# Transformer stack with attention, retention, SSD and recurrent mixers and gated FFNs

A Trainium2 kernel in raw Bass, and a series of changes to it. Each change is traced through the code, then its result is given.

The kernel runs FFN and mixer layers over a `[1024, 512]` residual that stays in SBUF as eight tiles `X`. The large weight products go through `linear` and `linear_tok`, which multiply high and low float32r halves of weights and activations into PSUM banks taken from `LIN`; each finished bank goes to a drain generator placed on `bg`. Python code builds one instruction list per engine, and `tick` interleaves the drains, attention, retention and recurrence with the matmuls according to modelled queue times. Every `op` returns a token (queue, semaphore, count), and `wait` inserts a semaphore wait for each token that is not `None` and that no earlier wait of the same queue covers. Scratch tiles in `SC` and banks in `LIN` and `MB` are handed out with the tokens of their last users, so that the next user waits for them.

## The inputs

The reference program's inputs, by name, type and shape:

~~~text
x: float32 [1, 512, 1024]
ffn1_norm: float32 [2, 1024]
ffn1_w_gate: float32 [2, 1024, 2816]
ffn1_w_up: float32 [2, 1024, 2816]
ffn1_w_down: float32 [2, 2816, 1024]
mix_norm: float32 [2, 1024]
w_in: float32 [2, 1024, 7680]
a_q_norm: float32 [2, 64]
a_k_norm: float32 [2, 64]
a_lambda_q1: float32 [2, 64]
a_lambda_k1: float32 [2, 64]
a_lambda_q2: float32 [2, 64]
a_lambda_k2: float32 [2, 64]
a_subln: float32 [2, 128]
b_q_norm: float32 [2, 64]
b_k_norm: float32 [2, 64]
b_rel_bias: float32 [2, 8, 320]
c_out_norm: float32 [2, 4, 128]
w_branch_a: float32 [2, 512, 1024]
w_branch_b: float32 [2, 512, 1024]
w_branch_c: float32 [2, 512, 1024]
w_out: float32 [2, 1024, 1024]
ffn2_norm: float32 [2, 1024]
ffn2_w_gate: float32 [2, 1024, 2816]
ffn2_w_up: float32 [2, 1024, 2816]
ffn2_w_down: float32 [2, 2816, 1024]
norm_mix_2: float32 [1, 1024]
w_in_2: float32 [1, 1024, 4104]
ssd_conv_w_2: float32 [1, 4, 1024]
ssd_conv_b_2: float32 [1, 1024]
ssd_dt_bias_2: float32 [1, 8]
ssd_a_log_2: float32 [1, 8]
ssd_d_2: float32 [1, 8]
ssd_norm_2: float32 [1, 512]
lru_conv_w_2: float32 [1, 4, 512]
lru_conv_b_2: float32 [1, 512]
lru_wa_2: float32 [1, 8, 64, 64]
lru_ba_2: float32 [1, 512]
lru_wx_2: float32 [1, 8, 64, 64]
lru_bx_2: float32 [1, 512]
lru_lambda_2: float32 [1, 512]
w_out_2: float32 [1, 1536, 1024]
norm_ffn_2: float32 [1, 1024]
w_gate_2: float32 [1, 1024, 2816]
w_up_2: float32 [1, 1024, 2816]
w_down_2: float32 [1, 2816, 1024]
norm_final_2: float32 [1024]
~~~

## The kernel

This version passes the check below. Parts that the changes do not touch are left out, as marked.

~~~python
import math
import numpy as np
import concourse.bass as bass
from concourse import mybir
from concourse.alu_op_type import AluOpType as ALU
F32 = mybir.dt.float32
F32R = mybir.dt.float32r
ACT = mybir.ActivationFunctionType
P = 128
T = 512
D = 1024
KD = 8
FT = 22
NEG = -1.0e30
KC = 4
RAW = 4
SPLIT = 3
NSC = 10
LEAD = 0.0
CALM = 3.0
RATES = [1.0, 1.0, 1.0, 1.0, 1.5]
VEC = {}
def vec_layout():
    at, out = 0, {}
    names = []
    for l in range(2):
        names += [(f"n1_{l}", 8), (f"nm_{l}", 8), (f"n2_{l}", 8), (f"aq_{l}", 1), (f"ak_{l}", 1), (f"bq_{l}", 1),
                  (f"bk_{l}", 1), (f"sub_{l}", 1), (f"co_{l}", 4)]
    names += [("nm2", 8), ("nf2", 8), ("fin", 8), ("cw", 32), ("cb", 8), ("dsk", 4), ("sn", 4), ("lcw", 16),
              ("lcb", 4), ("ba", 4), ("bx", 4), ("lam", 4), ("dtb", 8), ("alog", 8)]
    for n, k in names:
        out[n] = (at, k)
        at += k
    return out, at
VEC, NVEC = vec_layout()
NCONST = 5 * 128 + 2 * 512
EVERYWHERE = (ACT.Copy, ACT.Square, ACT.Abs)
def width(ap):
    n = 1
    for x in ap.shape[1:]:
        n *= x
    return n
def cost(ap):
    return 0.06 + width(ap) / 950.0
class Queue:
    def __init__(self, name, sem, ends):
        self.name, self.sem, self.n, self.items, self.seen = name, sem, 0, [], {}
        self.t, self.ends = 0.0, ends
    def wait(self, toks):
        for t in toks:
            if t is None:
                continue
            key, sem, v = t
            self.t = max(self.t, self.ends.get((key, v), 0.0) + 0.1)
            if self.seen.get(key, 0) < v:
                self.seen[key] = v
                self.items.append((0, sem, v))
    def run(self, fn, cost=0.0):
        self.t += cost
        self.items.append((1, fn, None))
    def op(self, fn, cost=0.1):
        self.n += 1
        self.t += cost
        self.ends[(self.name, self.n)] = self.t
        self.items.append((2, fn, self.sem))
        return (self.name, self.sem, self.n)
    def last(self):
        return (self.name, self.sem, self.n) if self.n else None
# ... lines 69 to 76 left out
class Slots:
    def __init__(self, aps):
        self.free = [(a, []) for a in aps]
    def get(self):
        return self.free.pop(0)
    def put(self, ap, toks):
        self.free.append((ap, list(toks)))
class Program:
    def __init__(self, nc, dram, plan):
        self.nc, self.d, self.plan, self.dry = nc, dram, plan, plan is None
        self.rec = []
        self.bg = []
        self.credit = 0.0
        tag = "d" if self.dry else "k"
        self.sems = []
        if self.dry:
            mk = lambda n: None
        else:
            mk = lambda n: nc.alloc_semaphore(n)
        self.ends = {}
        self.afunc = None
        self.PE = Queue("pe", mk("s_pe"), self.ends)
        self.V = Queue("dve", mk("s_dve"), self.ends)
        self.A = Queue("act", mk("s_act"), self.ends)
        self.G = Queue("pool", mk("s_pool"), self.ends)
        self.S = Queue("sp", mk("s_sp"), self.ends)
        self.rawsem = [mk(f"s_raw{i}") for i in range(RAW)]
        self.ldsem = mk("s_ld")
        self.nld = 0
        self.tsem = [mk(f"s_t{i}") for i in range(2)]
# ... lines 107 to 115 left out
    def sb(self, name, cols, dt=F32, at=None):
        off = self.off if at is None else at
        t = self.nc.alloc_sbuf_tensor_at(f"{self.tag}_{name}", [P, cols], dt, offset=off)
        if at is None:
            self.off += (cols * 4 + 31) // 32 * 32
        return t
    def tt(self, w, out, a, b, op, q=None):
        q = q or self.V
        q.wait(w)
        return q.op(lambda e: e.tensor_tensor(out, a, b, op), cost(out))
    def ts(self, w, out, a, s1, s2, op0, op1=ALU.bypass):
        self.V.wait(w)
        if s2 is None:
            return self.V.op(lambda e: e.tensor_scalar(out, a, s1, None, op0), cost(out))
        return self.V.op(lambda e: e.tensor_scalar(out, a, s1, s2, op0, op1), cost(out))
    def stt(self, w, out, a, s, b, op0, op1):
        self.V.wait(w)
        return self.V.op(lambda e: e.scalar_tensor_tensor(out=out, in0=a, scalar=s, in1=b, op0=op0, op1=op1), cost(out))
    def ttr(self, w, out, a, b, op0, op1, init, acc):
        self.V.wait(w)
        return self.V.op(lambda e: e.tensor_tensor_reduce(out, a, b, 1.0, init, op0, op1, acc), cost(out))
    def cpv(self, w, out, a):
        self.V.wait(w)
        return self.V.op(lambda e: e.tensor_copy(out, a), cost(out))
    def rcp(self, w, out, a):
        self.V.wait(w)
        return self.V.op(lambda e: e.reciprocal(out, a), cost(out))
    def ms(self, w, out, v):
        self.V.wait(w)
        return self.V.op(lambda e: e.memset(out, v))
    def ac(self, w, out, a, f, bias=0.0, scale=1.0, accum=None):
        c = 0.1 + width(out) / 1200.0
        if f not in EVERYWHERE and f != self.afunc:
            self.afunc = f
            c += 1.28
        self.A.wait(w)
        if accum is not None:
            return self.A.op(lambda e: e.activation(out, a, f, bias=bias, scale=scale, accum_out=accum), c + 0.1)
        return self.A.op(lambda e: e.activation(out, a, f, bias=bias, scale=scale), c)
    def mm(self, w, out, l, r, start, stop, inc=False):
        self.PE.wait(w)
        fn = lambda e: e.matmul(out, l, r, start=start, stop=stop, skip_group_check=True)
        c = width(r) / 2400.0 * (1 if l.dtype == F32R else 4)
        return self.PE.op(fn, c) if inc else self.PE.run(fn, c)
    def tr(self, w, out, a, ident, inc=False):
        self.PE.wait(w)
        fn = lambda e: e.transpose(out, a, ident)
        return self.PE.op(fn, 0.11) if inc else self.PE.run(fn, 0.11)
    def load(self, out, src, w=()):
        self.nld += 1
        self.G.wait(w)
        sem = self.ldsem
        self.G.run(lambda e: e.dma_start(out, src).then_inc(sem, 16))
    def load_t(self, i, out, src, w):
        self.ntl[i] += 1
        self.G.wait(w)
        sem = self.tsem[i]
        self.G.run(lambda e: e.dma_start(out, src).then_inc(sem, 16))
        return (f"t{i}", sem, 16 * self.ntl[i])
    def chunk(self, name, l, r0, kt, c0, nc_):
# ... lines 176 to 197 left out
    def release(self, i, tok):
        self.rel[i] = tok
    def _dma(self, i):
# ... lines 201 to 205 left out
        sem = self.rawsem[i % RAW]
        self.S.run(lambda e: e.dma_start(dst, src).then_inc(sem, 16))
    def _split(self, i):
        _, _, _, kt, _, n = self.plan[i]
# ... lines 210 to 220 left out
    def tick(self, n=1):
        for _ in range(n):
            for g in list(self.bg):
                try:
                    next(g)
                except StopIteration:
                    self.bg.remove(g)
    def quantum(self, rate):
        self.credit += rate
        while self.credit >= 1.0:
            self.credit -= 1.0
            self.tick()
    def ready(self, toks, slack=0.0):
        due = max([self.ends.get((t[0], t[2]), 0.0) for t in toks if t is not None] + [0.0])
        while due > self.PE.t + slack:
            yield
    def calm(self):
        while max(self.V.t, self.A.t) > self.PE.t + CALM:
            yield
    def bank(self, toks):
        b, fb = yield from self.wait_slot(self.MB)
        yield from self.ready(fb + toks, LEAD)
        return b, fb
    def bare(self):
        t = self.PE.t
        self.tick()
        if self.PE.t == t:
            self.PE.t += 0.3
    def until(self, ready):
        n = 0
        while not ready():
            self.bare()
            n += 1
            assert n < 10000
    def flush(self):
        while self.bg:
            self.bare()
    def take(self, slots):
        n = 0
        while not slots.free:
            self.bare()
            n += 1
            assert n < 10000
        return slots.get()
    def linear(self, name, l, r0, kts, c0, ncols, act, drain, rate=1, kc=KC):
        t = 0
        for g in range(0, ncols, 256):
            nt = min(256, ncols - g) // P
            banks = [self.take(self.LIN) for _ in range(nt)]
            done = [None] * nt
            k0 = 0
            while k0 < kts:
                kt = min(kc if nt == 2 else 2 * kc, kts - k0)
                i, wh, wl, th, tl = self.chunk(name, l, r0 + k0 * P, kt, c0 + g, nt * P)
                for m in range(nt):
                    b, fr = banks[m]
                    for k in range(kt):
                        xh, xl, t1, t2 = act(k0 + k)
                        lh, ll = wh[:, k, m * P:(m + 1) * P], wl[:, k, m * P:(m + 1) * P]
                        first, end = k0 + k == 0, k0 + k == kts - 1
                        self.mm(fr + [th, t1], b, lh, xh, first, False)
                        self.mm([t2], b, lh, xl, False, False)
                        last = k == kt - 1
                        tok = self.mm([tl], b, ll, xh, False, end, inc=last)
                        if k % 2 and not last:
                            self.quantum(rate)
                    done[m] = tok
                    if m < nt - 1:
                        self.quantum(rate)
                self.release(i, done[-1])
                k0 += kt
                if k0 < kts:
                    self.quantum(rate)
            for m in range(nt):
                self.bg.append(drain(t + m, banks[m][0], done[m]))
            t += nt
            self.quantum(rate)
    def linear_tok(self, name, l, c0, act, drain, rate=1):
        banks = [self.take(self.LIN) for _ in range(4)]
        done = [None] * 4
        for k0 in range(0, KD, 2):
            i, wh, wl, th, tl = self.chunk(name, l, k0 * P, 2, c0, 512)
            for m in range(4):
                b, fr = banks[m]
                for k in range(2):
                    xh, xl, t1, t2 = act(k0 + k)
                    first, end = k0 + k == 0, k0 + k == KD - 1
                    s = slice(m * P, (m + 1) * P)
                    self.mm(fr + [th, t1], b, xh[:, s], wh[:, k, :], first, False)
                    self.mm([t2], b, xl[:, s], wh[:, k, :], False, False)
                    tok = self.mm([tl], b, xh[:, s], wl[:, k, :], False, end, inc=(k == 1))
                done[m] = tok
                if m < 3:
                    self.quantum(rate)
            self.release(i, done[3])
            if k0 < KD - 2:
                self.quantum(rate)
        for m in range(4):
            self.bg.append(drain(m, banks[m][0], done[m]))
        self.quantum(rate)
    def rstd(self, w, bank, scale, eps, r=None):
        m, fm = yield from self.wait_slot(self.SC)
        fr = []
        if r is None:
            r, fr = yield from self.wait_slot(self.SC)
        t0 = self.ts(list(w) + fm, m, bank, scale, eps, ALU.mult, ALU.add)
        t1 = self.ac([t0] + fr, r, m, ACT.Ln)
# ... lines 328 to 352 left out
    def norm_r(self, n):
# ... lines 354 to 357 left out
        for _ in range(n):
            yield
        b, fb = (yield from self.bank([acc])) if n else (yield from self.wait_slot(self.MB))
        t = self.mm(fb + [acc, self.t_const], b, self.ones, self.ACC, True, True, inc=True)
        self.acc_free = [t]
# ... lines 363 to 368 left out
    def norm_x(self, gname):
        self.xt = [None] * KD
        pe = self.PE.last()
        g0 = VEC[gname][0]
        def run():
            yield from self.norm_r(3)
            held = None
            for k in range(KD + 1):
                if k < KD:
                    s, fs = yield from self.wait_slot(self.SC)
                    t0 = self.stt([self.r_tok, self.xtok[k]] + fs, s, self.X[k], self.vec[:, g0 + k:g0 + k + 1], self.R,
                                  ALU.mult, ALU.mult)
                    self.xread[k] = [t0]
                    th = self.ac([t0, pe], self.XH[k], s, ACT.Copy)
                if held:
                    sp, hp = held
                    tl_ = self.tt([hp], self.XL[k - 1], sp, self.XH[k - 1].bitcast(F32), ALU.subtract)
                    self.xt[k - 1] = (hp, tl_)
                    self.SC.put(sp, [tl_])
                if k < KD:
                    held = (s, th)
                    yield from self.calm()
            self.normed = True
        self.normed = False
        self.bg.append(run())
    def uact(self, k):
        return self.UH[k], self.UL[k], self.ut[k][0], self.ut[k][1]
    def xact(self, k):
        return self.XH[k], self.XL[k], self.xt[k][0], self.xt[k][1]
    def split_to(self, w, src, h, lo, free=()):
        t1 = self.ac(list(w) + list(free), h, src, ACT.Copy)
        t2 = self.tt([t1] + list(free), lo, src, h.bitcast(F32), ALU.subtract)
        return t1, t2
    def ffn(self, l, wg, wu, wd, gname, scale, base, nextg):
        G = self.sb(f"G{base}", 24 * T, F32R, at=self.phase)
        gh = [G[:, (2 * i) * T:(2 * i + 1) * T] for i in range(12)]
        gl = [G[:, (2 * i + 1) * T:(2 * i + 2) * T] for i in range(12)]
        self.norm_x(gname)
        start = self.marks()
        gt = [None] * 12
        gfree = [start] * 12
        for f0, fn in ((0, 12), (12, 10)):
            for j in range(0, fn, 2):
                sil = {}
                early = f0 + j == 0
                def dgate(m, bank, tok, sil=sil, early=early):
                    s, fs = yield from self.wait_slot(self.SC)
                    if early:
                        while self.r_tok is None:
                            yield
                        t0 = self.tt([tok, self.r_tok] + fs, s, bank, self.R, ALU.mult)
                        self.LIN.put(bank, [t0])
                        t = self.ac([t0], s, s, ACT.Silu)
                    else:
                        t = self.ac([tok] + fs, s, bank, ACT.Silu)
                        self.LIN.put(bank, [t])
                    sil[m] = (s, t)
                def dup(m, bank, tok, j=j, sil=sil, early=early):
                    while m not in sil:
                        yield
                    s, t = sil[m]
                    t2 = self.tt([t, tok], s, bank, s, ALU.mult)
                    self.LIN.put(bank, [t2])
                    if early:
                        t2 = self.tt([t2, self.r_tok], s, s, self.R, ALU.mult)
                    a, b = self.split_to([t2], s, gh[j + m], gl[j + m], gfree[j + m])
                    gt[j + m] = (a, b)
                    self.SC.put(s, [b])
                c = (f0 + j) * P
                act = self.uact if early else self.xact
                self.linear(wg, l, 0, KD, c, 256, act, dgate)
                self.linear(wu, l, 0, KD, c, 256, act, dup)
                if early:
                    self.until(lambda: self.normed)
            self.flush()
            last_half = f0 > 0
            def ddown(m, bank, tok):
                t = self.stt([tok, self.xtok[m]] + self.xread[m], self.X[m], bank, scale, self.X[m], ALU.mult, ALU.add)
                self.LIN.put(bank, [t])
                self.xtok[m] = t
                self.xread[m] = []
                if last_half:
                    self.whole_x(m, t, nextg, start)
                return
                yield
            self.linear(wd, l, f0 * P, fn, 0, D, lambda k: (gh[k], gl[k], gt[k][0], gt[k][1]), ddown)
            gfree = [[self.PE.last()]] * 12
        self.flush()
    def marks(self):
        return [q.last() for q in (self.PE, self.V, self.A)]
    def attend(self, heads, comps, q, k, v, dv, tab, finish, lam=None):
# ... lines 460 to 464 left out
        for i in range(len(items) + 7):
            if i - 6 >= 0 and i - 6 < len(items):
                h, qb, c = items[i - 6]
                d = st[i - 6]
                if "tp" in d:
# ... lines 470 to 479 left out
                    if qb == 3:
                        if h % per == 0:
                            out = yield from self.wait_slot(self.MB)
                        ob, fo = out
                        yield from self.ready(copies[h] + fo, LEAD)
# ... lines 485 to 559 left out
    def wait_slot(self, slots):
        n = 0
        while not slots.free:
            yield
            n += 1
            assert n < 10000
        return slots.get()
    def small(self):
        self.smi = (self.smi + 1) % 16
        return self.smi * 4
    def qk_norm(self, bank, tok, gcol, dst, rope, dtok, free, early=False):
        if early:
            while self.r_tok is None:
# ... lines 573 to 576 left out
        self.LIN.put(bank, [tc])
        s, fs = yield from self.wait_slot(self.SC)
        t = self.ac([tc] + fs, s, dst, ACT.Square)
        yield
# ... lines 581 to 591 left out
        dtok.append(t)
    def rotate(self, dst, t):
        b, fb = yield from self.bank([t])
        t0 = self.mm(fb + [t, self.t_const], b, self.perm, dst, True, True, inc=True)
        yield
        s, fs = yield from self.wait_slot(self.SC)
        t1 = self.tt([t0] + fs, s, b, self.sin, ALU.mult)
        self.MB.put(b, [t1])
# ... lines 600 to 621 left out
    def tables(self, at, tag, start):
        TT_ = self.sb(tag + "tt", 2 * T, at=at)
# ... lines 624 to 630 left out
            def done(toks):
                self.tabfree[i] = list(toks)
            return ap, t, done
        return table
    def copy_out(self, tiles, toks, free, on_dve=False):
        def f(m, bank, tok):
            if on_dve:
                t = self.cpv([tok] + free, tiles(m), bank)
            else:
                t = self.ac([tok] + free, tiles(m), bank, ACT.Copy)
            self.LIN.put(bank, [t])
            toks[m] = t
            return
            yield
        return f
    def pair_out(self, Y, m0, ytoks, free):
        tl = lambda R, i: R[:, i * T:(i + 1) * T]
        def f(m, o, tok):
            yield
            ytoks[m0 + m] = self.split_to([tok], o, tl(Y, 2 * (m0 + m)), tl(Y, 2 * (m0 + m) + 1), free)
            self.MB.put(o, list(ytoks[m0 + m]))
        return f
    def add_x(self, nextg, free):
        def dout(m, bank, tok):
            t = self.tt([tok, self.xtok[m]] + self.xread[m], self.X[m], bank, self.X[m], ALU.add)
            self.LIN.put(bank, [t])
            self.xtok[m] = t
            self.xread[m] = []
            self.whole_x(m, t, nextg, free)
            return
            yield
        return dout
    def mixer(self, l, nextg):
        self.norm_x(f"nm_{l}")
        ph = self.phase
        KB = 1024
        start = self.marks()
        tg = f"m{l}"
        R1a = self.sb(tg + "qkva", 12 * T, at=ph)
        MRG = self.sb(tg + "mrg", 8 * T, at=ph)
        YB = self.sb(tg + "yb", 8 * T, F32R, at=ph + 16 * KB)
        R2b = self.sb(tg + "qkvb", 12 * T, at=ph + 32 * KB)
        R2c = self.sb(tg + "vgc", 8 * T, at=ph + 32 * KB)
        YA = self.sb(tg + "ya", 8 * T, F32R, at=ph + 56 * KB)
        YC = self.sb(tg + "yc", 8 * T, F32R, at=ph + 56 * KB)
        PTt = self.sb(tg + "pt", 4 * T, at=ph + 72 * KB)
        QKC = self.sb(tg + "qkc", 4 * T, at=ph + 84 * KB)
# ... lines 678 to 684 left out
        vt = [None] * 4
        def win(c0, n, drain, rate=1.0, act=None):
            self.linear("w_in", l, 0, KD, c0, n, act or self.xact, drain, rate)
        win(0, 512, lambda m, b, t: self.qk_norm(b, t, qga, tl(R1a, m), True, qt[m], [tqa] + start, True), 1.0, self.uact)
# ... lines 689 to 701 left out
        def head_norm(o, tok, w, gcol, eps, Y, m, ytoks, free, gate=None):
            yield
            s, fs = yield from self.wait_slot(self.SC)
            t = self.ac([tok] + fs, s, o, ACT.Square)
            yield
            b, fb = yield from self.bank([t])
            t = self.mm(fb + [t, self.t_const], b, self.ones, s, True, True, inc=True)
            self.SC.put(s, [t])
            yield
            r, tr_, tb_ = yield from self.rstd([t], b, 1.0 / P, eps)
            self.MB.put(b, [tb_])
            t = self.stt([tr_, tok] + w, r, o, gcol, r, ALU.mult, ALU.mult)
            self.MB.put(o, [t])
            if gate is not None:
                t = self.tt([t, gate[1]], r, r, gate[0], ALU.mult)
            ytoks[m] = self.split_to([t], r, tl(Y, 2 * m), tl(Y, 2 * m + 1), free)
            self.SC.put(r, [ytoks[m][1]])
        self.bg.append(self.attend(
            4, 2,
            lambda h, c: (half(tl(R1a, h), c), qt[h][0]),
            lambda h, c: (half(tl(R1a, 4 + h), c), qt[4 + h][0]),
            lambda h: (lambda kt: tl(R1a, 8 + kt)[:, h * P:(h + 1) * P], vt), P,
            lambda h: maskt,
            lambda h, o, t: head_norm(o, t, [tsg], sg, 1e-6, YA, h, ya, begin),
            lam=self.neglam[l]))
        qtb = [[] for _ in range(8)]
        vtb = [None] * 4
        rA = RATES[0]
        win(1536, 512, lambda m, b, t: self.qk_norm(b, t, qgb, tl(R2b, m), False, qtb[m], [tqb] + start), rA)
        win(2048, 512, lambda m, b, t: self.qk_norm(b, t, vc(f"bk_{l}"), tl(R2b, 4 + m), False, qtb[4 + m], start), rA)
# ... lines 732 to 742 left out
        qc = [None] * 4
        def rdrain(m0):
            def f(m, bank, tok):
                dst = tl(QKC, m0 + m)
                t = self.ac([tok] + begin, dst, bank, ACT.Copy)
                self.LIN.put(bank, [t])
                yield
                t = yield from self.rotate(dst, t)
                qc[m0 + m] = t
            return f
        def branch(i, name, Y, yt, rate):
            sg_ = {}
            for j in range(0, 8, 2):
                def dg(m, bank, tok, j=j):
                    s, fs = yield from self.wait_slot(self.SC)
                    t = self.ac([tok] + fs, s, bank, ACT.Sigmoid)
                    self.LIN.put(bank, [t])
                    sg_[j + m] = (s, t)
                def db(m, bank, tok, j=j):
                    while j + m not in sg_:
                        yield
                    s, t = sg_.pop(j + m)
                    dst = tl(MRG, j + m)
                    if i == 0:
                        t2 = self.tt([t, tok] + aft, dst, bank, s, ALU.mult)
                        self.LIN.put(bank, [t2])
                    else:
                        t1 = self.tt([t, tok], s, bank, s, ALU.mult)
                        self.LIN.put(bank, [t1])
                        t2 = self.tt([t1, mtok[j + m]], dst, dst, s, ALU.add)
                    self.SC.put(s, [t2])
                    mtok[j + m] = t2
                win(4608 + i * 1024 + j * P, 256, dg, rate)
                self.linear(name, l, 0, 4, j * P, 256,
                            lambda k: (tl(Y, 2 * k), tl(Y, 2 * k + 1), yt[k][0], yt[k][1]), db, rate)
        branch(0, "w_branch_a", YA, ya, RATES[1])
        win(3072, 256, rdrain(0), RATES[1])
        win(3328, 256, rdrain(2), RATES[1])
        self.flush()
        aft2 = self.marks()
        vtc = [None] * 4
        gtc = [None] * 4
        def gdrain(m, bank, tok):
            t = self.ac([tok] + aft2, tl(R2c, 4 + m), bank, ACT.Silu)
            self.LIN.put(bank, [t])
            gtc[m] = t
            return
            yield
        def retention():
            for h in range(4):
                da, dt_, ddone = table(self.d["decay"][h])
                q = half(tl(QKC, h // 2), h)
                k = half(tl(QKC, 2 + h // 2), h)
                PT, fpt = yield from self.wait_slot(self.PTS)
                pts = []
                sc = {}
                for kt in range(5):
                    if kt < 4:
                        n = T - kt * P
                        b, fb = yield from self.bank([qc[h // 2], qc[2 + h // 2]])
                        t = self.mm(fb + [qc[h // 2], qc[2 + h // 2]], b[:, 0:n], k[:, kt * P:(kt + 1) * P], q[:, kt * P:T],
                                    True, True, inc=True)
                        sc[kt] = (b, t)
                    if kt:
                        b, t = sc.pop(kt - 1)
                        n = T - (kt - 1) * P
                        t2 = self.tt([t, dt_] + fpt, PT[:, (kt - 1) * (T + P):kt * T], b[:, 0:n], da[:, 0:n], ALU.mult)
                        self.MB.put(b, [t2])
                        pts.append(t2)
                    yield
                ddone([t2])
                while None in vtc:
                    yield
                ob, fo = yield from self.bank(pts)
                for kt in range(4):
                    t = self.mm(pts + fo + vtc, ob[:, kt * P:T], tl(R2c, kt)[:, h * P:(h + 1) * P],
                                PT[:, kt * T + kt * P:(kt + 1) * T], kt == 0, kt == 3, inc=(kt == 3))
                self.PTS.put(PT, [t])
                while gtc[h] is None:
                    yield
                self.bg.append(head_norm(ob, t, [], vc(f"co_{l}", h), 1e-6, YC, h, yc, aft2, gate=(tl(R2c, 4 + h), gtc[h])))
                yield
        self.bg.append(retention())
        self.linear_tok("w_in", l, 3584, self.xact, self.copy_out(lambda m: tl(R2c, m), vtc, aft2, True), RATES[2])
        win(4096, 512, gdrain, RATES[2])
        branch(1, "w_branch_b", YB, yb, RATES[2])
        self.flush()
        branch(2, "w_branch_c", YC, yc, 1.0)
        self.flush()
        pe = self.PE.last()
        mt = [self.split_to([mtok[k], pe], tl(MRG, k), self.XH[k], self.XL[k]) for k in range(8)]
        self.linear("w_out", l, 0, 8, 0, D, lambda k: (self.XH[k], self.XL[k], mt[k][0], mt[k][1]),
                    self.add_x(nextg, self.marks()))
        self.flush()
    def mixer2(self, nextg):
        self.norm_x("nm2")
        ph = self.phase
        KB = 1024
        start = self.marks()
        Y = self.sb("ycat", 24 * T, F32R, at=ph)
        Z = self.sb("z2", 4 * T, at=ph + 16 * KB)
        GE = self.sb("ge2", 4 * T, at=ph + 24 * KB)
        QKV = self.sb("qkv2", 12 * T, at=ph + 48 * KB)
        PTt = self.sb("pt2", 4 * T, at=ph + 72 * KB)
        XC = self.sb("xc2", 4 * T, at=ph + 80 * KB)
        WB = self.sb("wbd", 8 * P, at=ph + 92 * KB)
        U = self.sb("u2", T, at=ph + 96 * KB)
# ... lines 850 to 857 left out
        for i, nm in enumerate(("lru_wa_2", "lru_wx_2")):
            for m in range(4):
                for j in range(2):
                    dst = WB[j * 64:j * 64 + 64, (i * 4 + m) * P + j * 64:(i * 4 + m) * P + j * 64 + 64]
                    src = self.d[nm][0, 2 * m + j]
                    sem = self.wbsem
                    self.G.run(lambda e, dst=dst, src=src, sem=sem: e.dma_start(dst, src).then_inc(sem, 16))
        twb = ("wb", self.wbsem, 16 * 16)
        sp, q1, q2, q3 = (self.sm3[:, 296 + 4 * i:300 + 4 * i] for i in range(4))
        lam = self.vec[:, VEC["lam"][0]:VEC["lam"][0] + 4]
        t = self.ts([self.t_vec], sp, lam, -1.0, None, ALU.mult)
        t = self.softplus(sp, q1, q2, q3, [t])
        tsp = self.ts([t], sp, sp, -8.0, None, ALU.mult)
        tnsp = self.ts([tsp], q1, sp, -1.0, None, ALU.mult)
        def win(c0, n, drain, rate=1.0, act=None):
            self.linear("w_in_2", 0, 0, KD, c0, n, act or self.xact, drain, rate)
        def to(dst, toks, free, f=ACT.Copy):
            def drain(m, bank, tok):
                t = self.ac([tok] + free, dst(m), bank, f)
                self.LIN.put(bank, [t])
                toks[m] = t
                return
                yield
            return drain
        qte = [None] * 4
        QS = self.sb("qs2", 4 * T, at=ph + 32 * KB)
        def qearly(m, bank, tok):
            while self.r_tok is None:
                yield
            t = self.stt([tok, self.r_tok] + start, tl(QS, m), bank, 0.125, self.R, ALU.mult, ALU.mult)
            self.LIN.put(bank, [t])
            qte[m] = t
# ... lines 890 to 903 left out
        self.bg.append(self.attend(
# ... lines 905 to 908 left out
            lambda h: table(self.d["alibi"][h]), self.pair_out(Y, 0, yt, afq)))
        def conv(bank, tok, dst, wn, bn, m, free, nt):
            wc = lambda j: vc(wn, j * nt + m)
            t = self.ts([tok] + free, dst, bank, wc(3), vc(bn, m), ALU.mult, ALU.add)
            for j in (2, 1, 0):
                s = 3 - j
                t = self.stt([t], dst[:, s:T], bank[:, 0:T - s], wc(j), dst[:, s:T], ALU.mult, ALU.add)
            return t
        gt = [None] * 4
        xt_ = [None] * 4
        def xdrain(m, bank, tok):
            t = conv(bank, tok, tl(XC, m), "lcw", "lcb", m, begin, 4)
            self.LIN.put(bank, [t])
            xt_[m] = t
            return
            yield
        def recurrence():
            for m in range(4):
                while xt_[m] is None or gt[m] is None:
                    yield
                b, fb = yield from self.bank([xt_[m]])
                t = self.mm(fb + [xt_[m], twb], b, WB[:, m * P:(m + 1) * P], tl(XC, m), True, True, inc=True)
                b2, fb2 = yield from self.wait_slot(self.MB)
                t2 = self.mm(fb2, b2, WB[:, (4 + m) * P:(5 + m) * P], tl(XC, m), True, True, inc=True)
                yield
                r, fr = yield from self.wait_slot(self.SC)
                i_, fi = yield from self.wait_slot(self.SC)
                tr_ = self.ac([t] + fr, r, b, ACT.Sigmoid, bias=vc("ba", m))
                self.MB.put(b, [tr_])
                ti = self.ac([t2] + fi, i_, b2, ACT.Sigmoid, bias=vc("bx", m))
                self.MB.put(b2, [ti])
                yield
                tx = self.tt([ti, xt_[m]], tl(XC, m), i_, tl(XC, m), ALU.mult)
                h_ = i_
                tt1 = self.ac([tr_, tnsp, tx], h_, r, ACT.Tanh, scale=q1[:, m:m + 1])
                a_, fa = yield from self.wait_slot(self.SC)
                ta = self.ac([tr_, tsp] + fa, a_, r, ACT.Exp, scale=sp[:, m:m + 1])
                yield
                t = self.ts([tt1, ta], r, h_, 1.0, None, ALU.add)
                t = self.rcp([t], r, r)
                t = self.stt([t], h_, h_, 2.0, r, ALU.mult, ALU.mult)
                yield
                yield
# ... lines 952 to 966 left out
        dtt = [None]
        rT = RATES[3]
        def dtdrain(m, bank, tok):
            t = self.cpv([tok] + start, U[0:8, :], bank[0:8, :])
            self.LIN.put(bank, [t])
            dtt[0] = t
            return
            yield
        for j in range(2):
            win(3080 + 256 * j, 256, to(lambda m, j=j: tl(GE, 2 * j + m), gtj := [None] * 2, start, ACT.Gelu_apprx_tanh), rT)
            self.until(lambda: None not in gtj)
            gt[2 * j:2 * j + 2] = gtj
            win(3592 + 256 * j, 256, lambda m, b, t, j=j: xdrain(2 * j + m, b, t), rT)
        win(1536, 512, to(lambda m: tl(Z, m), zt, start, ACT.Silu), rT)
        win(3072, 128, dtdrain, rT)
        sm = self.sm3
        dt_, dta, cs, tot, ncs, dec, w1, w2 = (sm[:, 32 * i:32 * i + 32] for i in range(8))
        av = sm[:, 256:264]
        cdec = sm[:, 264:296]
        b3 = lambda a: a.rearrange("p (c h) -> p c h", c=4)
        dtb = self.vec[:, VEC["dtb"][0]:VEC["dtb"][0] + 8]
        alog = self.vec[:, VEC["alog"][0]:VEC["alog"][0] + 8]
        bc8 = lambda a: a.rearrange("p (c h) -> p c h", c=1).broadcast_to([P, 4, 8])
        sd = {}
# ... lines 991 to 1019 left out
        CV = self.sb("cv2", 8 * T, at=ph + 48 * KB)
        XDT = self.sb("xdt", 4 * T, at=ph + 64 * KB)
        BTK = self.sb("btk", 2 * T, at=ph + 72 * KB)
        CBT = self.sb("cbt", 2 * T, at=ph + 76 * KB)
        PRV = self.sb("prv", 3 * T, at=ph + 80 * KB)
        XDC = self.sb("xdc", T, at=ph + 86 * KB)
        SEG = self.sb("seg", T, at=ph + 88 * KB)
# ... lines 1027 to 1029 left out
        def cdrain(m, bank, tok):
            t = conv(bank, tok, tl(CV, m), "cw", "cb", m, aft, 8)
            self.LIN.put(bank, [t])
            yield
            ct[m] = self.ac([t], tl(CV, m), tl(CV, m), ACT.Silu)
# ... lines 1035 to 1037 left out
        def ssd_setup():
# ... lines 1039 to 1050 left out
            for g in range(2):
                b, fb = yield from self.wait_slot(self.MB)
                for c in range(4):
                    t = self.tr(fb + [ct[4 + g]], b[:, c * P:(c + 1) * P], tl(CV, 4 + g)[:, c * P:(c + 1) * P], self.ident, inc=(c == 3))
                b2, fb2 = yield from self.wait_slot(self.MB)
                for c in range(4):
                    s = slice(c * P, (c + 1) * P)
# ... lines 1058 to 1081 left out
        def ssd_head(h):
            g = h // 4
            b, fb = yield from self.wait_slot(self.MB)
            for c in range(4):
                col = dta[:, c * 8 + h:c * 8 + h + 1].broadcast_to([P, P])
# ... lines 1087 to 1103 left out
            if h % 2 == 0:
                outs[h // 2] = yield from self.wait_slot(self.MB)
            else:
                while h // 2 not in outs or not outs.get(("even", h // 2)):
# ... lines 1108 to 1111 left out
            for c in range(4):
                s = slice(c * P, (c + 1) * P)
                t = self.mm(fo + [tL, xdt_t[c]], o[base:base + 64, s], tl(XDT, c)[:, h * 64:(h + 1) * 64], sL[:, s], c == 0, c == 0, inc=(c == 0))
                if c:
                    t = self.mm([te, prev_t[c - 1]], o[base:base + 64, s], tl(PRV, c - 1)[:, h * 64:(h + 1) * 64], sC[:, s],
                                False, True, inc=True)
            self.SC.put(sL, [t])
            self.SC.put(sC, [t])
            outs[("even", h // 2)] = True
            yield
            if h % 2:
                m = h // 2
                t = self.stt([t, ct[m]], tl(CV, m), tl(CV, m), vc("dsk", m), o, ALU.mult, ALU.add)
                self.MB.put(o, [t])
                yg[m] = self.tt([t, zt[m]], tl(CV, m), tl(CV, m), tl(Z, m), ALU.mult)
        def ssd_norm(g):
            s0, f0 = yield from self.wait_slot(self.SC)
            s1, f1 = yield from self.wait_slot(self.SC)
            ta = self.ac([yg[2 * g]] + f0, s0, tl(CV, 2 * g), ACT.Square)
            tb = self.ac([yg[2 * g + 1]] + f1, s1, tl(CV, 2 * g + 1), ACT.Square)
            tc = self.tt([ta, tb], s0, s0, s1, ALU.add)
            self.SC.put(s1, [tc])
            yield
            b, fb = yield from self.bank([tc])
            t = self.mm(fb + [tc], b, self.ones, s0, True, True, inc=True)
            self.SC.put(s0, [t])
            yield
            r, tr_, tb_ = yield from self.rstd([t], b, 1.0 / 256, 1e-5)
            self.MB.put(b, [tb_])
            for j in range(2):
                m = 2 * g + j
                t = self.stt([tr_], tl(CV, m), tl(CV, m), vc("sn", m), r, ALU.mult, ALU.mult)
                yt[4 + m] = self.split_to([t], tl(CV, m), tl(Y, 8 + 2 * m), tl(Y, 9 + 2 * m), aft + [yg[i] for i in range(4)])
            self.SC.put(r, [t])
# ... lines 1146 to 1161 left out
        def part1(m, bank, tok):
            t = self.tt([tok, self.xtok[m]] + self.xread[m], self.X[m], bank, self.X[m], ALU.add)
            self.LIN.put(bank, [t])
            self.xtok[m] = t
            self.xread[m] = []
            return
            yield
# ... lines 1169 to 1174 left out
    def softplus(self, x, e, s, p, w):
        t = self.ac(list(w), e, x, ACT.Abs)
        t = self.ac([t], e, e, ACT.Exp, scale=-1.0)
        t = self.ts([t], s, e, 2.0, None, ALU.add)
        t = self.rcp([t], s, s)
        t = self.tt([t], s, s, e, ALU.mult)
        t = self.tt([t], e, s, s, ALU.mult)
        t = self.ts([t], p, e, 1.0 / 19, 1.0 / 17, ALU.mult, ALU.add)
        for c in (15, 13, 11, 9, 7, 5, 3, 1):
            t = self.tt([t], p, p, e, ALU.mult)
            t = self.ts([t], p, p, 1.0 / c, None, ALU.add)
        t = self.stt([t], p, p, 2.0, s, ALU.mult, ALU.mult)
        t2 = self.ts([t], x, x, 0.0, None, ALU.max)
        return self.tt([t, t2], x, x, p, ALU.add)
    def build(self):
        Xt = self.sb("x", 8 * T)
        XHt = self.sb("xh", 8 * T, F32R)
        XLt = self.sb("xl", 8 * T, F32R)
        RWt = self.sb("raw", RAW * 1024)
        WHt = self.sb("wh", SPLIT * 1024, F32R)
        WLt = self.sb("wl", SPLIT * 1024, F32R)
        C = self.sb("const", NCONST)
        Vv = self.sb("vec", NVEC)
        sm = self.sb("sm", 64)
        sm2 = self.sb("sm2", 16)
        sm3 = self.sb("sm3", 312)
        ACCt = self.sb("acc", T)
        Rt = self.sb("r", T)
        SCt = self.sb("sc", NSC * T)
        self.phase = (self.off + 63) // 64 * 64
        tl = lambda R, i, n=T: R[:, i * n:(i + 1) * n]
        UHt = self.sb("uh", 8 * T, F32R, at=self.phase + 56 * 1024)
        ULt = self.sb("ul", 8 * T, F32R, at=self.phase + 72 * 1024)
        self.X = [tl(Xt, i) for i in range(8)]
        self.XH = [tl(XHt, i) for i in range(8)]
# ... lines 1210 to 1234 left out
        vsem = self.vsem
        self.A.run(lambda e: e.dma_start(Vv[:, :], self.d["vpack"]).then_inc(vsem, 16))
        for i in range(4):
            sem = self.xsem[i]
            self.A.run(lambda e, i=i, sem=sem: e.dma_start(X3[:, 2 * i:2 * i + 2, :], xs[:, 2 * i:2 * i + 2, :]).then_inc(sem, 16))
        self.load(C[:, :], self.d["cpack"])
        self.load(lamt[:, :], self.d["lampack"])
# ... lines 1242 to 1272 left out
        for k in range(8):
            self.S.wait([toks[k]])
            self.S.run(lambda e, k=k: e.dma_start(out[:, k, :], self.X[k]).then_inc(osem, 16))
        self.S.wait([("out", osem, 128)])
def build_program(nc, dram, stages=9):
    psum = [nc.alloc_psum_tensor(f"bank{i}", [P, T], F32)[:, :] for i in range(8)]
# ... lines 1279 to 1286 left out
        def _(e):
            prog.S.play(e)
        @block.gpsimd
        def _(e):
            prog.G.play(e)
        @block.scalar
        def _(e):
            prog.A.play(e)
        @block.vector
        def _(e):
            prog.V.play(e)
        @block.tensor
        def _(e):
            prog.PE.play(e)
def constants():
# ... lines 1302 to 1313 left out
    cos = np.tile(np.cos(ang).T, (4, 1)).astype(f)
    sin = np.tile(np.sin(ang).T, (4, 1)).astype(f)
# ... lines 1316 to 1326 left out
    seg = np.tile(np.where(np.arange(P)[None, :] >= p, 0.0, NEG), (1, 4)).astype(f)
    return {"cpack": cpack, "decay": decay, "maskA": mask, "alibi": alibi, "segmask": seg}
BIG = ["ffn1_w_gate", "ffn1_w_up", "ffn1_w_down", "w_in", "w_branch_a", "w_branch_b", "w_branch_c", "w_out",
# ... lines 1330 to 1371 left out
def kernel(**inputs):
# ... lines 1373 to 1376 left out
    dram = {k[3:]: nc.dram_tensor(k, v.shape, mybir.dt.from_np(v.dtype), kind="ExternalInput").ap() for k, v in arrays.items()}
    dram["out"] = nc.dram_tensor("out_0", (D, T), F32, kind="ExternalOutput").ap()
# ... lines 1379 to 1382 left out
~~~

## The check

Each version is built for the chip and then run in the instruction-level simulator with its race detector on. The run must end, and the outputs must be finite and agree with the reference within bounds. A version can fail by a data race (a PSUM bank conflict among them), a semaphore race, a deadlock, NaN or inf, wrong values, a read of memory that it has not written, or a refusal by the build. The simulator fills memory that was never written with NaN and refuses most reads of bytes that still belong to an earlier tile.

## Change 1, to the kernel above

~~~diff
--- before.py
+++ after.py
@@ -34,7 +34,8 @@
     return out, at
 VEC, NVEC = vec_layout()
 NCONST = 5 * 128 + 2 * 512
-EVERYWHERE = (ACT.Copy, ACT.Square, ACT.Abs)
+EVERYWHERE = (ACT.Copy, ACT.Square, ACT.Abs, ACT.Identity)
+LNEXP = "natural_log_exp_and_others"
 def width(ap):
     n = 1
     for x in ap.shape[1:]:
@@ -145,9 +146,14 @@
         return self.V.op(lambda e: e.memset(out, v))
     def ac(self, w, out, a, f, bias=0.0, scale=1.0, accum=None):
         c = 0.1 + width(out) / 1200.0
-        if f not in EVERYWHERE and f != self.afunc:
-            self.afunc = f
-            c += 1.28
+        if f not in EVERYWHERE:
+            s = LNEXP if f in (ACT.Exp, ACT.Ln) else f
+            if s != self.afunc:
+                self.afunc = s
+                if s == LNEXP:
+                    self.A.run(lambda e: e.preload_act_table_set(LNEXP), 1.28)
+                else:
+                    c += 1.28
         self.A.wait(w)
         if accum is not None:
             return self.A.op(lambda e: e.activation(out, a, f, bias=bias, scale=scale, accum_out=accum), c + 0.1)
@@ -395,6 +401,10 @@
         return self.UH[k], self.UL[k], self.ut[k][0], self.ut[k][1]
     def xact(self, k):
         return self.XH[k], self.XL[k], self.xt[k][0], self.xt[k][1]
+    def sigmoid(self, w, out, z, bias=0.0):
+        t0 = self.ac(w, out, z, ACT.Exp, bias=bias, scale=-1.0)
+        t = self.ts([t0], out, out, 1.0, None, ALU.add)
+        return t0, self.rcp([t], out, out)
     def split_to(self, w, src, h, lo, free=()):
         t1 = self.ac(list(w) + list(free), h, src, ACT.Copy)
         t2 = self.tt([t1] + list(free), lo, src, h.bitcast(F32), ALU.subtract)
@@ -755,8 +765,8 @@
             for j in range(0, 8, 2):
                 def dg(m, bank, tok, j=j):
                     s, fs = yield from self.wait_slot(self.SC)
-                    t = self.ac([tok] + fs, s, bank, ACT.Sigmoid)
-                    self.LIN.put(bank, [t])
+                    t0, t = self.sigmoid([tok] + fs, s, bank)
+                    self.LIN.put(bank, [t0])
                     sg_[j + m] = (s, t)
                 def db(m, bank, tok, j=j):
                     while j + m not in sg_:
@@ -783,7 +793,9 @@
         vtc = [None] * 4
         gtc = [None] * 4
         def gdrain(m, bank, tok):
-            t = self.ac([tok] + aft2, tl(R2c, 4 + m), bank, ACT.Silu)
+            dst = tl(R2c, 4 + m)
+            _, t = self.sigmoid([tok] + aft2, dst, bank)
+            t = self.tt([t], dst, dst, bank, ALU.mult)
             self.LIN.put(bank, [t])
             gtc[m] = t
             return
@@ -977,7 +989,13 @@
             self.until(lambda: None not in gtj)
             gt[2 * j:2 * j + 2] = gtj
             win(3592 + 256 * j, 256, lambda m, b, t, j=j: xdrain(2 * j + m, b, t), rT)
-        win(1536, 512, to(lambda m: tl(Z, m), zt, start, ACT.Silu), rT)
+        def zdrain(m, bank, tok):
+            _, t = self.sigmoid([tok] + start, tl(Z, m), bank)
+            zt[m] = self.tt([t], tl(Z, m), tl(Z, m), bank, ALU.mult)
+            self.LIN.put(bank, [zt[m]])
+            return
+            yield
+        win(1536, 512, zdrain, rT)
         win(3072, 128, dtdrain, rT)
         sm = self.sm3
         dt_, dta, cs, tot, ncs, dec, w1, w2 = (sm[:, 32 * i:32 * i + 32] for i in range(8))
@@ -1197,7 +1215,7 @@
         Vv = self.sb("vec", NVEC)
         sm = self.sb("sm", 64)
         sm2 = self.sb("sm2", 16)
-        sm3 = self.sb("sm3", 312)
+        sm3 = self.sb("sm3", 320)
         ACCt = self.sb("acc", T)
         Rt = self.sb("r", T)
         SCt = self.sb("sc", NSC * T)
~~~

The change computes the branch gate, `gdrain` and `zdrain` sigmoids as `Exp`, add and reciprocal through a new `sigmoid` helper, has `ac` preload one table set for `Exp` and `Ln`, and widens `sm3`. Two things are to be checked: whether each `bank` is returned to `LIN` only under a token that covers its last read, and whether every activation runs with a set that holds its function.

In `dg` the only instruction that reads `bank` is the `Exp` inside `sigmoid`; the add and the reciprocal work on `out`, which is `s`. `self.LIN.put(bank, [t0])` carries that `Exp`, and `sg_` keeps the reciprocal's token for `db`. In `gdrain` and `zdrain` the bank is read twice, by the `Exp` and by the closing `tt`. That `tt` waits for the reciprocal, which follows the add, which waits for the `Exp`. Both drains return the bank under the `tt`, so both reads are covered.

`ac` gives `Exp` and `Ln` one name, `LNEXP`, and queues the preload ahead of the activation whenever `afunc` holds anything else, `None` included. Any other function outside `EVERYWHERE` stores itself in `afunc`, so the next `Exp` or `Ln` preloads again. The Trainium skill's page "ScalarE: Activation LUTs" states that this set holds both functions, and that the back end places a load before every activation that needs one.

The arithmetic `1 / (1 + exp(-z))` is the sigmoid itself, taken on projections of tiles that `norm_x` multiplied by `self.R`.

Verdict: it passes the check.

Result: the version passed the check.

## Change 2, to the kernel above

~~~diff
--- before.py
+++ after.py
@@ -35,6 +35,8 @@
 VEC, NVEC = vec_layout()
 NCONST = 5 * 128 + 2 * 512
 EVERYWHERE = (ACT.Copy, ACT.Square, ACT.Abs)
+SETS = {(ACT.Ln, ACT.Exp): "natural_log_exp_and_others", (ACT.Exp, ACT.Tanh): "exp_and_others",
+        (ACT.Sigmoid, ACT.Tanh): "sigmoid_and_others"}
 def width(ap):
     n = 1
     for x in ap.shape[1:]:
@@ -94,7 +96,7 @@
         else:
             mk = lambda n: nc.alloc_semaphore(n)
         self.ends = {}
-        self.afunc = None
+        self.aset = ()
         self.PE = Queue("pe", mk("s_pe"), self.ends)
         self.V = Queue("dve", mk("s_dve"), self.ends)
         self.A = Queue("act", mk("s_act"), self.ends)
@@ -145,9 +147,13 @@
         return self.V.op(lambda e: e.memset(out, v))
     def ac(self, w, out, a, f, bias=0.0, scale=1.0, accum=None):
         c = 0.1 + width(out) / 1200.0
-        if f not in EVERYWHERE and f != self.afunc:
-            self.afunc = f
-            c += 1.28
+        if f not in EVERYWHERE and f not in self.aset:
+            self.aset = next((x for x in SETS if f in x), (f,))
+            name = SETS.get(self.aset)
+            if name:
+                self.A.run(lambda e: e.preload_act_table_set(name), 1.28)
+            else:
+                c += 1.28
         self.A.wait(w)
         if accum is not None:
             return self.A.op(lambda e: e.activation(out, a, f, bias=bias, scale=scale, accum_out=accum), c + 0.1)
@@ -650,9 +656,9 @@
             ytoks[m0 + m] = self.split_to([tok], o, tl(Y, 2 * (m0 + m)), tl(Y, 2 * (m0 + m) + 1), free)
             self.MB.put(o, list(ytoks[m0 + m]))
         return f
-    def add_x(self, nextg, free):
+    def add_x(self, nextg, free, scale=1.0):
         def dout(m, bank, tok):
-            t = self.tt([tok, self.xtok[m]] + self.xread[m], self.X[m], bank, self.X[m], ALU.add)
+            t = self.stt([tok, self.xtok[m]] + self.xread[m], self.X[m], bank, scale, self.X[m], ALU.mult, ALU.add)
             self.LIN.put(bank, [t])
             self.xtok[m] = t
             self.xread[m] = []
@@ -713,7 +719,7 @@
             t = self.stt([tr_, tok] + w, r, o, gcol, r, ALU.mult, ALU.mult)
             self.MB.put(o, [t])
             if gate is not None:
-                t = self.tt([t, gate[1]], r, r, gate[0], ALU.mult)
+                t = self.stt([t, gate[1]], r, r, 0.5, gate[0], ALU.mult, ALU.mult)
             ytoks[m] = self.split_to([t], r, tl(Y, 2 * m), tl(Y, 2 * m + 1), free)
             self.SC.put(r, [ytoks[m][1]])
         self.bg.append(self.attend(
@@ -755,7 +761,7 @@
             for j in range(0, 8, 2):
                 def dg(m, bank, tok, j=j):
                     s, fs = yield from self.wait_slot(self.SC)
-                    t = self.ac([tok] + fs, s, bank, ACT.Sigmoid)
+                    t = self.ac([tok] + fs, s, bank, ACT.Tanh, scale=0.5)
                     self.LIN.put(bank, [t])
                     sg_[j + m] = (s, t)
                 def db(m, bank, tok, j=j):
@@ -764,10 +770,10 @@
                     s, t = sg_.pop(j + m)
                     dst = tl(MRG, j + m)
                     if i == 0:
-                        t2 = self.tt([t, tok] + aft, dst, bank, s, ALU.mult)
+                        t2 = self.stt([t, tok] + aft, dst, s, 1.0, bank, ALU.add, ALU.mult)
                         self.LIN.put(bank, [t2])
                     else:
-                        t1 = self.tt([t, tok], s, bank, s, ALU.mult)
+                        t1 = self.stt([t, tok], s, s, 1.0, bank, ALU.add, ALU.mult)
                         self.LIN.put(bank, [t1])
                         t2 = self.tt([t1, mtok[j + m]], dst, dst, s, ALU.add)
                     self.SC.put(s, [t2])
@@ -776,14 +782,14 @@
                 self.linear(name, l, 0, 4, j * P, 256,
                             lambda k: (tl(Y, 2 * k), tl(Y, 2 * k + 1), yt[k][0], yt[k][1]), db, rate)
         branch(0, "w_branch_a", YA, ya, RATES[1])
-        win(3072, 256, rdrain(0), RATES[1])
-        win(3328, 256, rdrain(2), RATES[1])
         self.flush()
         aft2 = self.marks()
         vtc = [None] * 4
         gtc = [None] * 4
         def gdrain(m, bank, tok):
-            t = self.ac([tok] + aft2, tl(R2c, 4 + m), bank, ACT.Silu)
+            dst = tl(R2c, 4 + m)
+            t = self.ac([tok] + aft2, dst, bank, ACT.Tanh, scale=0.5)
+            t = self.stt([t], dst, dst, 1.0, bank, ALU.add, ALU.mult)
             self.LIN.put(bank, [t])
             gtc[m] = t
             return
@@ -823,7 +829,7 @@
                 self.bg.append(head_norm(ob, t, [], vc(f"co_{l}", h), 1e-6, YC, h, yc, aft2, gate=(tl(R2c, 4 + h), gtc[h])))
                 yield
         self.bg.append(retention())
-        self.linear_tok("w_in", l, 3584, self.xact, self.copy_out(lambda m: tl(R2c, m), vtc, aft2, True), RATES[2])
+        self.linear_tok("w_in", l, 3584, self.xact, self.copy_out(lambda m: tl(R2c, m), vtc, aft2), RATES[2])
         win(4096, 512, gdrain, RATES[2])
         branch(1, "w_branch_b", YB, yb, RATES[2])
         self.flush()
@@ -832,7 +838,7 @@
         pe = self.PE.last()
         mt = [self.split_to([mtok[k], pe], tl(MRG, k), self.XH[k], self.XL[k]) for k in range(8)]
         self.linear("w_out", l, 0, 8, 0, D, lambda k: (self.XH[k], self.XL[k], mt[k][0], mt[k][1]),
-                    self.add_x(nextg, self.marks()))
+                    self.add_x(nextg, self.marks(), 0.5))
         self.flush()
     def mixer2(self, nextg):
         self.norm_x("nm2")
@@ -977,7 +983,14 @@
             self.until(lambda: None not in gtj)
             gt[2 * j:2 * j + 2] = gtj
             win(3592 + 256 * j, 256, lambda m, b, t, j=j: xdrain(2 * j + m, b, t), rT)
-        win(1536, 512, to(lambda m: tl(Z, m), zt, start, ACT.Silu), rT)
+        def zdrain(m, bank, tok):
+            dst = tl(Z, m)
+            t = self.ac([tok] + start, dst, bank, ACT.Tanh, scale=0.5)
+            zt[m] = self.stt([t], dst, dst, 1.0, bank, ALU.add, ALU.mult)
+            self.LIN.put(bank, [zt[m]])
+            return
+            yield
+        win(1536, 512, zdrain, rT)
         win(3072, 128, dtdrain, rT)
         sm = self.sm3
         dt_, dta, cs, tot, ncs, dec, w1, w2 = (sm[:, 32 * i:32 * i + 32] for i in range(8))
@@ -1123,7 +1136,7 @@
                 m = h // 2
                 t = self.stt([t, ct[m]], tl(CV, m), tl(CV, m), vc("dsk", m), o, ALU.mult, ALU.add)
                 self.MB.put(o, [t])
-                yg[m] = self.tt([t, zt[m]], tl(CV, m), tl(CV, m), tl(Z, m), ALU.mult)
+                yg[m] = self.stt([t, zt[m]], tl(CV, m), tl(CV, m), 0.5, tl(Z, m), ALU.mult, ALU.mult)
         def ssd_norm(g):
             s0, f0 = yield from self.wait_slot(self.SC)
             s1, f1 = yield from self.wait_slot(self.SC)
~~~

The change rewrites several sigmoid and SiLU gates as `Tanh` with later factors of 0.5, preloads table sets by group, removes the two `rdrain` projections, and moves the `vtc` copies to the scalar queue. Two things are to be checked: whether each doubled gate is halved exactly once on its path to the output, and whether all of `QKC` that `retention` reads is written and ordered by `qc`.

`Tanh` of half the input plus 1 is twice the sigmoid. `db` forms `(s + 1) * bank` in both arms, so every term in `MRG` is doubled, and `add_x` multiplies the `w_out` result by `0.5`. `gdrain` doubles the SiLU and `head_norm` applies `0.5` with `gate[0]`; `zdrain` doubles `Z` and `yg[m]` applies `0.5`. Each path is halved once.

`rdrain` sets `dst = tl(QKC, m0 + m)` and stores the token in `qc[m0 + m]`. The two removed `win` calls, two tiles each, were what started it for tiles 0 to 3. Now `rdrain` is only defined, and `qc = [None] * 4` keeps four `None` entries.

`retention` does not stop on that: `ready` filters `None`, and `Queue.wait` has `if t is None: continue`. The guard `while None in vtc` stands after the score matmuls. For `h = 0` and `kt = 0` the first matmul waits only for `fb` and reads `QKC` tiles 0 and 2, which that projection never filled. A chip would take stale bytes as queries and keys.

Verdict: it reads memory that it has not written, or goes out of bounds.

Result: the version read memory that it had not written, or went out of bounds.

~~~text
RuntimeError: Attempt to read data for sbuf tensor k_m0qkc_134 (id: 91) accessed memory that's uninitialized
~~~

## Change 3, to the kernel above

~~~diff
--- before.py
+++ after.py
@@ -35,6 +35,8 @@
 VEC, NVEC = vec_layout()
 NCONST = 5 * 128 + 2 * 512
 EVERYWHERE = (ACT.Copy, ACT.Square, ACT.Abs)
+SETS = {(ACT.Ln, ACT.Exp): "natural_log_exp_and_others", (ACT.Exp, ACT.Tanh): "exp_and_others",
+        (ACT.Sigmoid, ACT.Tanh): "sigmoid_and_others"}
 def width(ap):
     n = 1
     for x in ap.shape[1:]:
@@ -94,7 +96,7 @@
         else:
             mk = lambda n: nc.alloc_semaphore(n)
         self.ends = {}
-        self.afunc = None
+        self.aset = ()
         self.PE = Queue("pe", mk("s_pe"), self.ends)
         self.V = Queue("dve", mk("s_dve"), self.ends)
         self.A = Queue("act", mk("s_act"), self.ends)
@@ -145,9 +147,13 @@
         return self.V.op(lambda e: e.memset(out, v))
     def ac(self, w, out, a, f, bias=0.0, scale=1.0, accum=None):
         c = 0.1 + width(out) / 1200.0
-        if f not in EVERYWHERE and f != self.afunc:
-            self.afunc = f
-            c += 1.28
+        if f not in EVERYWHERE and f not in self.aset:
+            self.aset = next((x for x in SETS if f in x), (f,))
+            name = SETS.get(self.aset)
+            if name:
+                self.A.run(lambda e: e.preload_act_table_set(name), 1.28)
+            else:
+                c += 1.28
         self.A.wait(w)
         if accum is not None:
             return self.A.op(lambda e: e.activation(out, a, f, bias=bias, scale=scale, accum_out=accum), c + 0.1)
@@ -410,7 +416,7 @@
         for f0, fn in ((0, 12), (12, 10)):
             for j in range(0, fn, 2):
                 sil = {}
-                early = f0 + j == 0
+                early = f0 + j < 4
                 def dgate(m, bank, tok, sil=sil, early=early):
                     s, fs = yield from self.wait_slot(self.SC)
                     if early:
@@ -438,7 +444,7 @@
                 act = self.uact if early else self.xact
                 self.linear(wg, l, 0, KD, c, 256, act, dgate)
                 self.linear(wu, l, 0, KD, c, 256, act, dup)
-                if early:
+                if f0 + j == 2:
                     self.until(lambda: self.normed)
             self.flush()
             last_half = f0 > 0
@@ -650,9 +656,9 @@
             ytoks[m0 + m] = self.split_to([tok], o, tl(Y, 2 * (m0 + m)), tl(Y, 2 * (m0 + m) + 1), free)
             self.MB.put(o, list(ytoks[m0 + m]))
         return f
-    def add_x(self, nextg, free):
+    def add_x(self, nextg, free, scale=1.0):
         def dout(m, bank, tok):
-            t = self.tt([tok, self.xtok[m]] + self.xread[m], self.X[m], bank, self.X[m], ALU.add)
+            t = self.stt([tok, self.xtok[m]] + self.xread[m], self.X[m], bank, scale, self.X[m], ALU.mult, ALU.add)
             self.LIN.put(bank, [t])
             self.xtok[m] = t
             self.xread[m] = []
@@ -713,7 +719,7 @@
             t = self.stt([tr_, tok] + w, r, o, gcol, r, ALU.mult, ALU.mult)
             self.MB.put(o, [t])
             if gate is not None:
-                t = self.tt([t, gate[1]], r, r, gate[0], ALU.mult)
+                t = self.stt([t, gate[1]], r, r, 0.5, gate[0], ALU.mult, ALU.mult)
             ytoks[m] = self.split_to([t], r, tl(Y, 2 * m), tl(Y, 2 * m + 1), free)
             self.SC.put(r, [ytoks[m][1]])
         self.bg.append(self.attend(
@@ -755,7 +761,7 @@
             for j in range(0, 8, 2):
                 def dg(m, bank, tok, j=j):
                     s, fs = yield from self.wait_slot(self.SC)
-                    t = self.ac([tok] + fs, s, bank, ACT.Sigmoid)
+                    t = self.ac([tok] + fs, s, bank, ACT.Tanh, scale=0.5)
                     self.LIN.put(bank, [t])
                     sg_[j + m] = (s, t)
                 def db(m, bank, tok, j=j):
@@ -764,10 +770,10 @@
                     s, t = sg_.pop(j + m)
                     dst = tl(MRG, j + m)
                     if i == 0:
-                        t2 = self.tt([t, tok] + aft, dst, bank, s, ALU.mult)
+                        t2 = self.stt([t, tok] + aft, dst, s, 1.0, bank, ALU.add, ALU.mult)
                         self.LIN.put(bank, [t2])
                     else:
-                        t1 = self.tt([t, tok], s, bank, s, ALU.mult)
+                        t1 = self.stt([t, tok], s, s, 1.0, bank, ALU.add, ALU.mult)
                         self.LIN.put(bank, [t1])
                         t2 = self.tt([t1, mtok[j + m]], dst, dst, s, ALU.add)
                     self.SC.put(s, [t2])
@@ -783,7 +789,9 @@
         vtc = [None] * 4
         gtc = [None] * 4
         def gdrain(m, bank, tok):
-            t = self.ac([tok] + aft2, tl(R2c, 4 + m), bank, ACT.Silu)
+            dst = tl(R2c, 4 + m)
+            t = self.ac([tok] + aft2, dst, bank, ACT.Tanh, scale=0.5)
+            t = self.stt([t], dst, dst, 1.0, bank, ALU.add, ALU.mult)
             self.LIN.put(bank, [t])
             gtc[m] = t
             return
@@ -832,7 +840,7 @@
         pe = self.PE.last()
         mt = [self.split_to([mtok[k], pe], tl(MRG, k), self.XH[k], self.XL[k]) for k in range(8)]
         self.linear("w_out", l, 0, 8, 0, D, lambda k: (self.XH[k], self.XL[k], mt[k][0], mt[k][1]),
-                    self.add_x(nextg, self.marks()))
+                    self.add_x(nextg, self.marks(), 0.5))
         self.flush()
     def mixer2(self, nextg):
         self.norm_x("nm2")
@@ -977,7 +985,14 @@
             self.until(lambda: None not in gtj)
             gt[2 * j:2 * j + 2] = gtj
             win(3592 + 256 * j, 256, lambda m, b, t, j=j: xdrain(2 * j + m, b, t), rT)
-        win(1536, 512, to(lambda m: tl(Z, m), zt, start, ACT.Silu), rT)
+        def zdrain(m, bank, tok):
+            dst = tl(Z, m)
+            t = self.ac([tok] + start, dst, bank, ACT.Tanh, scale=0.5)
+            zt[m] = self.stt([t], dst, dst, 1.0, bank, ALU.add, ALU.mult)
+            self.LIN.put(bank, [zt[m]])
+            return
+            yield
+        win(1536, 512, zdrain, rT)
         win(3072, 128, dtdrain, rT)
         sm = self.sm3
         dt_, dta, cs, tot, ncs, dec, w1, w2 = (sm[:, 32 * i:32 * i + 32] for i in range(8))
@@ -1123,7 +1138,7 @@
                 m = h // 2
                 t = self.stt([t, ct[m]], tl(CV, m), tl(CV, m), vc("dsk", m), o, ALU.mult, ALU.add)
                 self.MB.put(o, [t])
-                yg[m] = self.tt([t, zt[m]], tl(CV, m), tl(CV, m), tl(Z, m), ALU.mult)
+                yg[m] = self.stt([t, zt[m]], tl(CV, m), tl(CV, m), 0.5, tl(Z, m), ALU.mult, ALU.mult)
         def ssd_norm(g):
             s0, f0 = yield from self.wait_slot(self.SC)
             s1, f1 = yield from self.wait_slot(self.SC)
~~~

The change rewrites several sigmoid and SiLU gates as `Tanh` with later factors of 0.5, preloads table sets by group, and runs the first two `ffn` column pairs on `UH` and `UL`. Two things are to be checked: whether each doubled gate is halved exactly once on its path to the output, and whether the early drains can all get their slots and banks while `norm_x` is still running.

`db` forms `(s + 1) * bank` from `Tanh` of half the input, which is twice the gated value, in both arms; `MRG` sums three doubled terms and `add_x` scales the `w_out` result by `0.5`. `gdrain` leaves twice the SiLU, and `head_norm` multiplies by `0.5` beside `gate[0]`. `zdrain` leaves twice the SiLU in `Z`, and `yg[m]` multiplies by `0.5`. Each is halved once.

Two early pairs give four `dgate` drains, each holding at most one of the ten `SC` slots while `self.r_tok` is `None`; `dup` takes none. In the lines printed `rstd` takes at most two slots, and the later loop in `norm_x` holds two, so six suffice. `norm_r` takes its bank from `MB`, not `LIN`. When `linear` lacks a `LIN` bank, `take` calls `bare`, which ticks `bg` and advances `PE.t`, so `norm_x` proceeds, `r_tok` appears and the drains return their banks.

`G` occupies 48 KiB from `phase`, below `UH` at 56 KiB and `UL` at 72 KiB, so writing `G` leaves both intact for the second pair. The wait for `normed` now follows that pair, so the third reaches `xact` with `xt` filled.

Verdict: it passes the check.

Result: the version passed the check.
